# A change to a kernel

A Trainium2 kernel in Tile. Each change is traced through the code before it is run; then its result is given, and at the end why.

## The inputs

From the reference program:

~~~python
D_MODEL = 1024
BATCH = 1
SEQ = 512
DEPTH = 2
CHUNK = 64
HEAD_DIM = 64
SWA_HEADS = 8
SWA_KV_HEADS = 2
SWA_GROUP = SWA_HEADS // SWA_KV_HEADS
SWA_WINDOW = 128
SWA_WIN_CHUNKS = (SWA_WINDOW + CHUNK - 1) // CHUNK
RWKV_HEADS = 4
RWKV_W_RANK = 64
RWKV_A_RANK = 64
RWKV_G_RANK = 128
RWKV_GN_EPS = 64e-5
FOX_HEADS = 4
FOX_BLOCK = 128
DSA_HEADS = 4
IDX_HEADS = 4
IDX_DIM = 64
DSA_TOPK_MAX = 256
DSA_BLOCK = 128
D_FF = 2816
N_EXPERTS = 8
TOP_K = 2
D_FF_EXPERT = 1408
N_DENSE = (DEPTH + 1) // 2
N_MOE = DEPTH // 2
N_BRANCHES = 4
DN_ALPHA = (2 * DEPTH) ** 0.25
DN_BETA = (8 * DEPTH) ** -0.25
LN_EPS = 1e-5
ATTN_SCALE = HEAD_DIM ** -0.5
IDX_SCALE = IDX_DIM ** -0.5
IDX_W_SCALE = IDX_HEADS ** -0.5
SWA_Q = SWA_HEADS * HEAD_DIM
SWA_KV = SWA_KV_HEADS * HEAD_DIM
RWKV_W = RWKV_HEADS * HEAD_DIM
FOX_W = FOX_HEADS * HEAD_DIM
DSA_W = DSA_HEADS * HEAD_DIM
MIX_WIDTHS = (SWA_Q, RWKV_W, FOX_W, DSA_W)
MIX_WIDTH = SWA_Q + RWKV_W + FOX_W + DSA_W
D_IN = sum(IN_GROUPS)
~~~

The reference program's inputs, by name, type and shape:

~~~text
x: float32 [1, 512, 1024]
w_in: float32 [2, 1024, 7368]
swa_sinks: float32 [2, 8]
rwkv_mu: float32 [2, 1024]
rwkv_w0: float32 [2, 256]
rwkv_w_up: float32 [2, 64, 256]
rwkv_a0: float32 [2, 256]
rwkv_a_up: float32 [2, 64, 256]
rwkv_g_up: float32 [2, 128, 256]
rwkv_k_k: float32 [2, 256]
rwkv_k_a: float32 [2, 256]
rwkv_r_k: float32 [2, 4, 64]
rwkv_gn_g: float32 [2, 256]
rwkv_gn_b: float32 [2, 256]
fox_f_bias: float32 [2, 4]
gate_bias: float32 [2, 4, 1024]
w_branch: float32 [2, 1280, 1024]
w_out: float32 [2, 1024, 1024]
ln_g: float32 [2, 2, 1024]
ln_b: float32 [2, 2, 1024]
ffn_w1: float32 [1, 1024, 2816]
ffn_w3: float32 [1, 1024, 2816]
ffn_w2: float32 [1, 2816, 1024]
router_w: float32 [1, 1024, 8]
router_b: float32 [1, 8]
exp_w1: float32 [1, 8, 1024, 1408]
exp_w3: float32 [1, 8, 1024, 1408]
exp_w2: float32 [1, 8, 1408, 1024]
~~~

## The kernel

This version passes the check below. Parts that the changes do not touch are left out, as marked.

~~~python
import math
from contextlib import ExitStack
import numpy as np
import concourse.bass as bass
import concourse.tile as tile
from concourse import mybir
F32 = mybir.dt.float32
F32R = mybir.dt.float32r
BF16 = mybir.dt.bfloat16
I32 = mybir.dt.int32
AF = mybir.ActivationFunctionType
OP = mybir.AluOpType
AX = mybir.AxisListType
PSUM = bass.MemoryType.PSUM
P = 128
T = 512
D = 1024
KB = D // P
TB = T // P
FF = 2816
FB = FF // P
NE = 8
FE = 1408
EB = FE // P
C = 64
NCH = T // C
ALPHA = math.sqrt(2.0)
NEG = -1.0e30
REPL = -3.4e38
INADM = -3.0e38
SWA0, RWKV0, FOX0, DSA0, GATE0 = 0, 768, 1792, 2564, 3272
TAGS = dict(rw=26, qk=10, o=12, pt=7, v=4, x=8, lc=4)
WBUFS = (2, 3)
# ... lines 34 to 39 stand in the diff
NVC = 456
# ... lines 41 to 47 stand in the diff
        self.pp = ctx.enter_context(tc.tile_pool(name="pp", bufs=2, space=PSUM))
        with tc.tile_pool(name="tmpc", bufs=1) as tp:
            self.consts(tp)
        self.scope = ctx.enter_context(ExitStack())
        self.vec = self.scope.enter_context(tc.tile_pool(name="vec", bufs=1))
        self.sp = self.scope.enter_context(tc.tile_pool(name="sp", bufs=2))
        self.rf = self.scope.enter_context(tc.tile_pool(name="rf", bufs=1))
    def tap(self, name, ap):
        if name in self.taps:
            self.nc.sync.dma_start(self.taps[name], ap)
    def ps(self, tag):
        return self.pp.tile([P, 512], F32, name="ps_" + tag, tag=tag, bufs=PTAGS[tag])
    def bt(self, tag, dt=F32):
        return self.rf.tile([P, T], dt, name="bt_" + tag, tag=tag, bufs=TAGS[tag])
    def raw(self):
        return self.wp.tile([P, 1024], F32, name="wraw", tag="wraw", bufs=WBUFS[0])
    def split(self, src, n, tag="w"):
        nc = self.nc
        hi = self.wp.tile([P, 1024], F32R, name="whi", tag="whi", bufs=WBUFS[1])
        lo = self.wp.tile([P, 1024], F32R, name="wlo", tag="wlo", bufs=WBUFS[1])
        shp = src.shape
        h, l = hi[:, :n], lo[:, :n]
# ... lines 70 to 72 left out
        with self.tc.high_priority():
            nc.scalar.copy(h, src)
            nc.vector.tensor_sub(l, src, h.bitcast(F32))
        return h, l
    def load_w(self, src, k, n):
        raw = self.raw()[:, :k * n].rearrange("p (k c) -> p k c", k=k)
        with self.tc.high_priority():
            self.nc.sync.dma_start(raw, src.rearrange("(k p) c -> p k c", p=P))
        return self.split(raw, k * n)
    def mm3(self, ps, wh, wl, xh, xl, start, stop):
        mm = self.nc.tensor.matmul
        mm(ps, wh, xh, start=start, stop=False)
        mm(ps, wh, xl, start=False, stop=False)
        mm(ps, wl, xh, start=False, stop=stop)
    def consts(self, tp):
# ... lines 88 to 90 left out
        nc.gpsimd.affine_select(self.ident, self.ident, pattern=[[1, P]], base=0, channel_multiplier=-1,
                                compare_op=OP.is_equal, fill=0.0)
# ... lines 93 to 100 left out
        nc.gpsimd.affine_select(self.m_causal, self.m_causal, pattern=[[-1, P]], base=0, channel_multiplier=1,
                                compare_op=OP.is_ge, fill=NEG)
        self.tri = cp.tile([P, P], F32, name="tri")
        nc.vector.memset(self.tri, 1.0)
        nc.gpsimd.affine_select(self.tri, self.tri, pattern=[[1, P]], base=0, channel_multiplier=-1,
                                compare_op=OP.is_ge, fill=0.0)
# ... lines 107 to 112 left out
        for half in range(2):
# ... lines 114 to 123 left out
        for par in range(2):
            for r in range(2):
                s = self.m_rw[64 * r:64 * r + 64, par, :]
                ac = 0 if par == 0 else 1
                for cb in range(2):
                    strict = cb == ac
                    sub = s[:, 64 * cb:64 * cb + 64]
                    nc.gpsimd.affine_select(sub, sub, pattern=[[1, 64]], base=-1 if strict else 0,
                                            channel_multiplier=-1, compare_op=OP.is_ge, fill=0.0)
# ... lines 133 to 144 left out
        nc.gpsimd.iota(ii, pattern=[[0, 1]], base=0, channel_multiplier=1)
        nc.gpsimd.iota(jj, pattern=[[1, 64]], base=0, channel_multiplier=0)
# ... lines 147 to 159 left out
        for l in range(6):
            nc.vector.tensor_scalar(t, jqf[:, 0, l], -1.0, 1.0, op0=OP.mult, op1=OP.add)
            nc.vector.tensor_scalar(t, t, iqf[:, 0, l:l + 1], None, op0=OP.mult)
            nc.vector.scalar_tensor_tensor(self.lev[:, l], jqf[:, 1, l], iqf[:, 1, l:l + 1], t,
                                           op0=OP.is_equal, op1=OP.mult)
        self.lev0t = cp.tile([P, 64], F32, name="lev0t")
        nc.vector.tensor_scalar(t, iqf[:, 0, 0:1].to_broadcast([P, 64]), -1.0, 1.0, op0=OP.mult, op1=OP.add)
        nc.vector.tensor_mul(t, t, jqf[:, 0, 0])
        nc.vector.scalar_tensor_tensor(self.lev0t, jqf[:, 1, 0], iqf[:, 1, 0:1], t, op0=OP.is_equal, op1=OP.mult)
# ... lines 169 to 173 left out
    def load_x(self, src):
        self.x = []
        for tb in range(TB):
            xt = [self.bt(self.xtag), self.bt(self.xtag)]
            for h in range(2):
                self.nc.sync.dma_start(xt[h], src[tb * P:(tb + 1) * P, h * 512:(h + 1) * 512])
            self.x.append(xt)
    def store_x(self, tb, dst):
        for h in range(2):
            self.nc.sync.dma_start(dst[tb * P:(tb + 1) * P, h * 512:(h + 1) * 512], self.x[tb][h])
    def new_xt(self):
        self.xh = self.xp.tile([P, KB, T], F32R, name="xh", tag="xh")
        self.xl = self.xp.tile([P, KB, T], F32R, name="xl", tag="xl")
    def transpose_x(self, tb, tags=("mm", "s")):
        nc = self.nc
        ts = slice(tb * P, (tb + 1) * P)
        for hf in range(2):
            pt = self.ps(tags[hf])
            for j in range(4):
                nc.tensor.transpose(pt[:, j * P:(j + 1) * P], self.x[tb][hf][:, j * P:(j + 1) * P], self.ident)
            p3 = pt.rearrange("p (a b) -> p a b", a=4)
            h = self.xh[:, hf * 4:hf * 4 + 4, ts]
            nc.scalar.copy(h, p3)
            nc.vector.tensor_sub(self.xl[:, hf * 4:hf * 4 + 4, ts], p3, h.bitcast(F32))
    def ln_consts(self, layer, which):
        nc = self.nc
        out = []
        for n in ("ln_g", "ln_b"):
            t = [self.bt(self.ctag), self.bt(self.ctag)]
            for h in range(2):
                nc.sync.dma_start(t[h], self.I[n][layer, which:which + 1, h * 512:(h + 1) * 512].to_broadcast([P, 512]))
            out.append(t)
        return out
    def stats(self, tb, half):
# ... lines 208 to 214 stand in the diff
        nc.vector.bn_aggr(mv, self.st[tb].rearrange("p a b -> p (a b)"))
# ... lines 216 to 221 stand in the diff
            nc.vector.scalar_tensor_tensor(x[h], x[h], rs, b[h], op0=OP.mult, op1=OP.add)
    def load_vecs(self, layer):
        nc, I = self.nc, self.I
        rows = self.bt("pt")[0:64, 0:P]
        self.vo = {}
        r = 0
        nc.vector.memset(rows, 0.0)
        for name, src in (("mu", I["rwkv_mu"][layer]), ("w0", I["rwkv_w0"][layer]), ("a0", I["rwkv_a0"][layer]),
                          ("k_k", I["rwkv_k_k"][layer]), ("k_a", I["rwkv_k_a"][layer]),
                          ("r_k", I["rwkv_r_k"][layer].rearrange("h d -> (h d)")),
                          ("gb", I["gate_bias"][layer].rearrange("i d -> (i d)"))):
            n = src.shape[0] // P
            nc.sync.dma_start(rows[r:r + n, :], src.rearrange("(n p) -> n p", p=P))
            self.vo[name] = r
            r += n
        pt = self.ps("r")
        nc.tensor.transpose(pt[:, 0:64], rows, self.ident[0:64, 0:64])
        self.V = self.vec.tile([P, 64], F32, name="V", tag="V")
        nc.vector.tensor_copy(self.V, pt[:, 0:64])
# ... lines 241 to 243 left out
        nc.vector.tensor_scalar(self.V1[:, m:m + 8], self.V[:, m:m + 8], -1.0, 1.0, op0=OP.mult, op1=OP.add)
        self.nsink = self.vec.tile([P, 8], F32, name="nsink", tag="nsink")
        nc.sync.dma_start(self.nsink, I["swa_sinks"][layer:layer + 1, :].to_broadcast([P, 8]))
        nc.vector.tensor_scalar(self.nsink, self.nsink, -1.0, None, op0=OP.mult)
        self.fb = self.vec.tile([P, 4], F32, name="fb", tag="fb")
        nc.sync.dma_start(self.fb, I["fox_f_bias"][layer:layer + 1, :].to_broadcast([P, 4]))
        self.gn = self.vec.tile([P, 2, 256], F32, name="gn", tag="gn")
        nc.sync.dma_start(self.gn[:, 0], I["rwkv_gn_g"][layer:layer + 1, :].to_broadcast([P, 256]))
        nc.sync.dma_start(self.gn[:, 1], I["rwkv_gn_b"][layer:layer + 1, :].to_broadcast([P, 256]))
        self.wa_up = self.vec.tile([P, 256], F32, name="wa_up", tag="wa_up")
        nc.sync.dma_start(self.wa_up[0:64], I["rwkv_w_up"][layer])
        nc.sync.dma_start(self.wa_up[64:128], I["rwkv_a_up"][layer])
        self.g_up = self.vec.tile([P, 256], F32, name="g_up", tag="g_up")
        nc.sync.dma_start(self.g_up, I["rwkv_g_up"][layer])
    def vcol(self, name, g, half=False):
        t = self.V1 if half else self.V
        return t[:, self.vo[name] + g:self.vo[name] + g + 1]
    def load_cols(self, layer, pieces):
        raw = self.raw().rearrange("p (k c) -> p k c", k=KB)
        o = 0
        with self.tc.high_priority():
            for c0, n in pieces:
                self.nc.sync.dma_start(raw[:, :, o:o + n],
                                       self.I["w_in"][layer, :, c0:c0 + n].rearrange("(k p) c -> p k c", p=P))
# ... lines 268 to 271 left out
        ps = self.ps("mm")
# ... lines 273 to 310 left out
    def v_proj(self, layer):
        nc, I = self.nc, self.I
        accs = [self.ps(t) for t in ("s", "t", "o", "mm")]
        w = I["w_in"][layer]
        for q in range(4):
            raw = self.raw()[:, :2 * NVC].rearrange("p (k c) -> p k c", k=2)
# ... lines 317 to 322 left out
            for kk in range(2):
                k = q * 2 + kk
                for tb in range(TB):
                    ts = slice(tb * P, (tb + 1) * P)
# ... lines 327 to 332 left out
        for tb in range(TB):
# ... lines 334 to 337 left out
    def attend(self, s3, nh, nk, nsink=None):
# ... lines 339 to 341 left out
        nm = mx[:, 2:2 + nh]
# ... lines 343 to 360 left out
        pt = self.ps("t")
# ... lines 362 to 370 left out
    def quad(self, b, nk, logits, kblocks, vcol, o, nsink=None):
# ... lines 372 to 391 left out
        ts = slice(b * P, (b + 1) * P)
        for g in range(2):
            self.put_o(o[g], ts, ot[:, g * P:(g + 1) * P])
    def new_o(self, key, tag="o"):
        self.o[key] = self.bt(tag, F32R), self.bt(tag, F32R)
        return self.o[key]
    def put_o(self, o, ts, ps):
        hi, lo = o
# ... lines 400 to 421 left out
        for tb in range(TB):
# ... lines 423 to 429 left out
        for off in (0, 32):
            nc.vector.tensor_sub(lf[:, :, off:off + 4], z[:, 0], z[:, 1])
        cps = self.ps("s")
        for tb in range(TB):
# ... lines 434 to 440 left out
        nc.scalar.activation(cx, cps, AF.Copy, scale=-8.0)
# ... lines 442 to 507 left out
    def rwkv_prep(self, g, r, k, wa, th, bonus):
# ... lines 509 to 517 left out
        for tb in range(TB):
# ... lines 519 to 526 left out
        for tb in range(TB):
# ... lines 528 to 531 left out
        ps = self.ps("r")
        nc.tensor.matmul(ps, self.wa_up[0:64, gs], th[0:64], start=True, stop=True)
        lw = self.bt("rw")
        nc.scalar.activation(lw, ps, AF.Tanh, scale=0.5, bias=self.vcol("w0", g, True))
        nc.vector.tensor_scalar(lw, lw, -0.5 * c, -0.5 * c, op0=OP.mult, op1=OP.add)
        ps = self.ps("r")
        nc.tensor.matmul(ps, self.wa_up[64:128, gs], wa[64:128], start=True, stop=True)
        a = self.bt("rw")
        nc.scalar.activation(a, ps, AF.Tanh, scale=0.5, bias=self.vcol("a0", g, True))
        nc.vector.tensor_scalar(a, a, 0.5, 0.5, op0=OP.mult, op1=OP.add)
        L, e_cur = self.bt("rw"), self.bt("rw")
        for tb in range(TB):
            ts = slice(tb * P, (tb + 1) * P)
# ... lines 545 to 549 left out
        nc.scalar.activation(e_neg, L, AF.Exp, scale=-1.0)
# ... lines 551 to 557 left out
        for q in range(2):
            for par in range(2):
                rows = slice(64 * par, 64 * par + 64)
                s0, s1 = (0, 1) if par == 0 else (1, 0)
                cs = slice(4 * q, 4 * q + 4)
# ... lines 563 to 566 left out
        for tb in range(TB):
# ... lines 568 to 571 left out
    def rwkv(self, layer, pr):
# ... lines 573 to 583 left out
        nc.scalar.activation(gl, gl, AF.Tanh, scale=0.5)
# ... lines 585 to 593 left out
        for tb in range(TB):
            ts = slice(tb * P, (tb + 1) * P)
# ... lines 596 to 600 left out
            for half in range(2):
                src = slice(64 * half, 64 * half + 64)
# ... lines 603 to 613 left out
        for c0 in (0, 4):
# ... lines 615 to 701 left out
            for tb in (c0 // 2, c0 // 2 + 1):
                yps = self.ps("y")
                for half in range(2):
                    ch = 2 * tb + half
                    yr = slice(64 * half, 64 * half + 64)
# ... lines 707 to 717 left out
                    for g in range(2):
                        for par in range(2):
                            rows = slice(64 * par, 64 * par + 64)
                            h = 2 * g + par
                            rs = ARt[g][ch // 4][:, ch % 4, 1 - par]
# ... lines 723 to 744 left out
                ts = slice(tb * P, (tb + 1) * P)
# ... lines 746 to 748 left out
                st = bp.tile([P, 4, 6], F32, name="gst", tag="gst", bufs=2)
                mv = bp.tile([P, 4, 2], F32, name="gmv", tag="gmv", bufs=2)
# ... lines 751 to 753 left out
                rs = bp.tile([P, 4], F32, name="grs", tag="grs", bufs=2)
# ... lines 755 to 776 left out
        ps = self.proj_b(layer, (GATE0 + i * D + c * P, P))
# ... lines 778 to 781 left out
    def merge(self, layer):
        tc, nc, I = self.tc, self.nc, self.I
# ... lines 784 to 792 left out
        for n, (name, i, nkb, r0) in enumerate(order):
            wb = I["w_branch"][layer, r0:r0 + nkb * P, :]
            oh = [self.o[(name, k)][0] for k in range(nkb)]
# ... lines 796 to 803 left out
                ps = self.ps("mm")
# ... lines 805 to 818 left out
        if layer == 1:
            self.scope.close()
            self.xtag, self.ctag = "x", "lc"
            self.sp = self.rf = self.ctx.enter_context(tc.tile_pool(name="mp", bufs=1))
        self.proj_a(lambda k0, nk, c0: I["w_out"][layer, k0 * P:(k0 + nk) * P, c0:c0 + 512], KB,
                    lambda k, ts: (mh[k][:, ts], ml[k][:, ts]), layer, 0)
    def proj_a(self, wsrc, nk, lhs, layer, which):
# ... lines 826 to 829 left out
        def mm(acc, k, tb, h, l):
            ah, al = lhs(k, slice(tb * P, (tb + 1) * P))
            nc.tensor.matmul(acc, ah, h, start=k == 0, stop=False)
            nc.tensor.matmul(acc, ah, l, start=False, stop=False)
            nc.tensor.matmul(acc, al, h, start=False, stop=k == nk - 1)
        def take(tb, half, acc):
            xs = self.x[tb][half]
            nc.vector.scalar_tensor_tensor(xs, xs, ALPHA, acc, op0=OP.mult, op1=OP.add)
            self.stats(tb, half)
        for half in range(2):
# ... lines 840 to 863 left out
        self.xsrc = self.xs[layer * 2 + which]
    def hot(self):
        return self.tc.high_priority(HOT)
# ... lines 867 to 871 left out
    def after(self, layer, which, tb):
        self.store_x(tb, self.xs[layer * 2 + which])
# ... lines 874 to 877 left out
        if f"x{layer}{which}_{tb}" in self.taps:
            for h in range(2):
                self.nc.sync.dma_start(self.taps[f"x{layer}{which}_{tb}"][:, h * 512:h * 512 + 512], self.x[tb][h])
    def hidden(self, w1, w3, nf):
        nc = self.nc
        gh, gl = [], []
        for f in range(nf):
                pss = []
                for w in (w1, w3):
                    h, l = self.load_w(w[:, f * P:(f + 1) * P], KB, P)
                    ps = self.ps("mm")
                    for k in range(KB):
                        self.mm3(ps, h[:, k], l[:, k], self.xh[:, k], self.xl[:, k], k == 0, k == KB - 1)
                    pss.append(ps)
                s = self.bt("pt")
                nc.scalar.activation(s, pss[0], AF.Silu)
                nc.vector.tensor_mul(s, s, pss[1])
                a, b = [self.bt("rw" if i < 26 else "qk" if i < 36 else "o", F32R) for i in (2 * f, 2 * f + 1)]
                nc.scalar.copy(a, s)
                nc.vector.tensor_sub(b, s, a.bitcast(F32))
                gh.append(a)
                gl.append(b)
        return gh, gl
    def ffn(self):
        I = self.I
        gh, gl = self.hidden(I["ffn_w1"][0], I["ffn_w3"][0], FB)
        self.proj_a(lambda k0, nk, c0: I["ffn_w2"][0, k0 * P:(k0 + nk) * P, c0:c0 + 512], FB,
                    lambda k, ts: (gh[k][:, ts], gl[k][:, ts]), 0, 1)
    def moe_raw(self):
        i = self.nraw = getattr(self, "nraw", -1) + 1
        return self.alt("wraw", i, WBUFS[0], F32)
    def alt(self, tag, i, nb, dt):
        n = nb + MBUFS[tag]
# ... lines 911 to 921 stand in the diff
            nc.vector.tensor_sub(lo[:, :n], src, hi[:, :n].bitcast(F32))
        return hi, lo
    def route_begin(self):
        nc, I, mp = self.nc, self.I, self.rf
        self.rw = mp.tile([P, KB, NE], F32, name="rwt")
        nc.sync.dma_start(self.rw, I["router_w"][0].rearrange("(k p) e -> p k e", p=P))
        self.rb = mp.tile([P, NE], F32, name="rb")
        nc.sync.dma_start(self.rb, I["router_b"][0:1, :].to_broadcast([P, NE]))
        it = lambda name, shape, pat, base, cm: (mp.tile([P] + shape, F32, name=name), pat, base, cm)
        self.num = {}
        for name, n, pat, base, cm in (("e", NE, [[1, NE]], 0, 0), ("s", NS, [[1, NS]], 0, 0),
                                       ("t", TB, [[P, TB]], 0, 1)):
            t = mp.tile([P, n], F32, name="num_" + name)
            nc.gpsimd.iota(t, pattern=pat, base=base, channel_multiplier=cm, allow_small_or_imprecise_dtypes=True)
            self.num[name] = t
        new = lambda name, shape: mp.tile([P] + shape, F32, name=name)
        self.tris = mp.tile([P, P], BF16, name="tris")
        nc.vector.memset(self.tris, 1.0)
        nc.gpsimd.affine_select(self.tris, self.tris, pattern=[[1, P]], base=-1, channel_multiplier=-1,
                                compare_op=OP.is_ge, fill=0.0)
        self.ones2 = mp.tile([P, P], BF16, name="ones2")
# ... lines 943 to 949 stand in the diff
                       allow_small_or_imprecise_dtypes=True)
        self.top = new("top", [TB, 8])
        self.idx = mp.tile([P, TB, 8], mybir.dt.uint32, name="idx")
        self.idf = new("idf", [TB, 2])
        self.oh = new("oh", [2, TB, NE])
        self.M = mp.tile([P, TB, NE], BF16, name="M")
        self.cum = new("cum", [TB, NE])
        self.rank = new("rank", [TB, NE])
    def route_tb(self, tb):
        nc, mp = self.nc, self.rf
        xT = mp.tile([P, KB, P], F32, name="xT", tag="xg", bufs=2)
        for hf in range(2):
            pt = self.ps("mm")
            for j in range(4):
                nc.tensor.transpose(pt[:, j * P:(j + 1) * P], self.x[tb][hf][:, j * P:(j + 1) * P], self.ident)
            p3 = pt.rearrange("p (a b) -> p a b", a=4)
            (nc.vector.tensor_copy if hf else nc.scalar.copy)(xT[:, hf * 4:hf * 4 + 4], p3)
        ps = self.ps("r")
        for k in range(KB):
            nc.tensor.matmul(ps[:, 0:NE], xT[:, k], self.rw[:, k], start=k == 0, stop=k == KB - 1)
        lg = mp.tile([P, NE], F32, name="lg", tag="lg", bufs=2)
        nc.vector.tensor_add(lg, ps[:, 0:NE], self.rb)
        nc.vector.max(self.top[:, tb], lg)
        nc.vector.max_index(self.idx[:, tb], self.top[:, tb], lg)
        nc.vector.tensor_copy(self.idf[:, tb], self.idx[:, tb, 0:2])
        for j in range(2):
            nc.vector.tensor_scalar(self.oh[:, j, tb], self.num["e"], self.idf[:, tb, j:j + 1], None, op0=OP.is_equal)
        nc.vector.tensor_add(self.M[:, tb], self.oh[:, 0, tb], self.oh[:, 1, tb])
        ps = self.ps("y")
        for b in range(tb + 1):
            nc.tensor.matmul(ps[:, 0:NE], self.tris if b == tb else self.ones2, self.M[:, b], start=b == 0, stop=b == tb)
        nc.vector.tensor_copy(self.cum[:, tb], ps[:, 0:NE])
        nc.vector.scalar_tensor_tensor(self.rank[:, tb], ps[:, 0:NE], 1.0, self.M[:, tb], op0=OP.add, op1=OP.mult)
    def dispatch(self):
        nc, mp = self.nc, self.rf
# ... lines 985 to 991 stand in the diff
        for e in range(NE):
            oh = mp.tile([P, TB, NS], BF16, name="ohs", tag="ohs", bufs=3)
            for tb in range(TB):
                nc.vector.tensor_scalar(oh[:, tb], self.sb, self.rank[:, tb, e:e + 1], None, op0=OP.is_equal)
            for tb in range(TB):
                nc.tensor.matmul(p2[:, e], oh[:, tb, 0:P], self.pb[:, tb], start=tb == 0, stop=tb == TB - 1,
                                 skip_group_check=True)
            r = 32 * (e % 4)
            for tb in range(TB):
                nc.tensor.matmul(p2[r:r + 32, 8 + e // 4], oh[:, tb, P:NS], self.pb[:, tb], start=tb == 0,
                                 stop=tb == TB - 1, skip_group_check=True)
            if e == 0:
                number(0, 1)
                self.tokens(0)
            if e == 3:
                number(1, 4)
                number(8, 9)
                self.more_tokens(0)
# ... lines 1010 to 1015 stand in the diff
                                          in_offset=bass.IndirectOffsetOnAxis(ap=col, axis=0))
        return t
    def tokens(self, e):
        nc = self.nc
        g = self.gather(self.xsrc, self.tok[:, e:e + 1], "xg")
        self.turn_rows(g, e % 2)
    def turn_rows(self, g, i):
        nc = self.nc
        for hf in range(2):
            pt = self.ps("ry"[hf])
            for j in range(4):
                nc.tensor.transpose(pt[:, j * P:(j + 1) * P], g[:, (hf * 4 + j) * P:(hf * 4 + j + 1) * P], self.ident)
            p3 = pt.rearrange("p (a b) -> p a b", a=4)
            h = self.xe[:, i, 0, hf * 4:hf * 4 + 4]
            nc.scalar.copy(h, p3)
            nc.vector.tensor_sub(self.xe[:, i, 1, hf * 4:hf * 4 + 4], p3, h.bitcast(F32))
    def more_tokens(self, q):
        nc = self.nc
        g = self.gather(self.xsrc, self.tok[:, 8 + q:9 + q], "xo")
        self.xo = self.rf.tile([P, KB, P], F32, name="xo", tag="xo", bufs=1)
        for hf in range(2):
            pt = self.ps("ry"[hf])
            for j in range(4):
                nc.tensor.transpose(pt[:, j * P:(j + 1) * P], g[:, (hf * 4 + j) * P:(hf * 4 + j + 1) * P], self.ident)
            p3 = pt.rearrange("p (a b) -> p a b", a=4)
            (nc.vector.tensor_copy if hf else nc.scalar.copy)(self.xo[:, hf * 4:hf * 4 + 4], p3)
    def triple(self):
        i = self.ntr = getattr(self, "ntr", -1) + 1
        return [self.ps(t) for t in (("mm", "mm", "mm") if i % 2 == 0 else ("s", "t", "o"))]
    def mm3x(self, ps, ah, al, wh, wl, start, stop):
        mm = self.nc.tensor.matmul
# ... lines 1047 to 1068 stand in the diff
                    mm(ps[:, :n], xh[:, k], a, start=k == 0, stop=False)
                    mm(ps[:, :n], xh[:, k], b, start=False, stop=False)
                    mm(ps[:, :n], xl[:, k], a, start=False, stop=k == KB - 1)
                raws.append(r3)
            for i in range(2):
                for j in range(2):
                    q = 32 * (2 * i + j)
                    mm(po[q:q + 32, :n], self.xo[:, k0 + i, r:r + 32], raws[j][:, i], start=k0 == 0,
                       stop=k0 == KB - 2, skip_group_check=True)
        g = self.rf.tile([P, 512], F32, name="g", tag="g", bufs=3)
        with self.tc.high_priority():
            nc.scalar.activation(g[:, :n], pa[:, :n], AF.Silu)
            nc.vector.tensor_mul(g[:, :n], g[:, :n], pb[:, :n])
            go = self.rf.tile([P, 512], F32, name="go", tag="go", bufs=2)
            nc.scalar.copy(go[:, :n], po[:, :n])
        return g, go, c, n
    def turn_main(self, g, c, n, gt):
        nc = self.nc
        nb = n // P
        pt = self.ps("r")
        for j in range(nb):
            nc.tensor.transpose(pt[:, j * P:(j + 1) * P], g[:, j * P:(j + 1) * P], self.ident)
        p3 = pt[:, :n].rearrange("p (a b) -> p a b", a=nb)
        h = gt[:, 0, c * 4:c * 4 + nb]
        with self.tc.high_priority():
            nc.scalar.copy(h, p3)
            nc.vector.tensor_sub(gt[:, 1, c * 4:c * 4 + nb], p3, h.bitcast(F32))
    def turn(self, st):
        nc = self.nc
        g, go, c, n = st
        nb = n // P
        gt, gto = self.gT
        self.turn_main(g, c, n, gt)
        pt = self.ps("y")
        for j in range(nb):
            nc.tensor.matmul(pt[:, j * 64:(j + 1) * 64], go[:, j * P:(j + 1) * P], self.ident64, start=True, stop=True)
        p3 = pt[:, :nb * 64].rearrange("p (a b) -> p a b", a=nb)
        o = gto[:, c * 4:c * 4 + nb]
        with self.tc.high_priority():
            nc.scalar.activation(o, p3[:, :, 0:32], AF.Silu)
            nc.vector.tensor_mul(o, o, p3[:, :, 32:64])
    def new_gT(self):
        self.gT = (self.rf.tile([P, 2, EB, P], F32R, name="gt", tag="gt", bufs=2),
                   self.rf.tile([P, EB, 32], F32, name="gto", tag="gto", bufs=2))
    def down(self, e, gT):
        nc, I = self.nc, self.I
        mm = nc.tensor.matmul
        gt, gto = gT
        p0, p1, po = self.triple()
        for f0 in range(0, EB, 2):
            fs = range(f0, min(EB, f0 + 2))
            raws = []
            for f in fs:
                raw = self.moe_raw()
                with self.tc.high_priority():
                    nc.sync.dma_start(raw, I["exp_w2"][0, e, f * P:(f + 1) * P, :])
                h, l = self.moe_split(raw)
                for hf, ps in enumerate((p0, p1)):
                    a, b = h[:, hf * 512:(hf + 1) * 512], l[:, hf * 512:(hf + 1) * 512]
                    mm(ps, gt[:, 0, f], a, start=f == 0, stop=False)
                    mm(ps, gt[:, 0, f], b, start=False, stop=False)
                    mm(ps, gt[:, 1, f], a, start=False, stop=f == EB - 1)
                raws.append(raw)
            for f, raw in zip(fs, raws):
                for hf in range(2):
# ... lines 1134 to 1139 stand in the diff
            nc.scalar.copy(y[:, 0:512], p0)
            nc.vector.tensor_copy(y[:, 512:], p1)
            nc.gpsimd.dma_start(self.Y[e * P:(e + 1) * P, :], y)
            nc.scalar.copy(yo, po)
        return yo
    def down_more(self, e, yo):
        nc = self.nc
        ps = self.ps("y")
# ... lines 1148 to 1154 stand in the diff
        tc, nc, I, mp = self.tc, self.nc, self.I, self.rf
        mm = nc.tensor.matmul
        new = lambda name, shape, dt=F32: mp.tile([P] + shape, dt, name=name)
        nt = NE * NR
        ps = self.ps("r")
        for b in range(TB):
            mm(ps[:, 0:NE], self.ones2, self.M[:, b], start=b == 0, stop=b == TB - 1)
        cnt = new("cnt", [NE])
        nc.vector.tensor_copy(cnt, ps[:, 0:NE])
        mx = new("cmax", [1])
        nc.vector.tensor_reduce(mx, cnt, op=OP.max, axis=AX.X)
        mxi = new("cmaxi", [1], I32)
        nc.vector.tensor_copy(mxi, mx)
        most = nc.values_load(mxi[0:1, 0:1], min_val=0, max_val=T)
        with tc.If(most > NS):
            num = mp.tile([P, T], F32, name="num_f", tag="g", bufs=3)
            nc.gpsimd.iota(num, pattern=[[1, T]], base=0, channel_multiplier=0, allow_small_or_imprecise_dtypes=True)
            need = new("need", [NE, NR])
            for j in range(NR):
                nc.vector.tensor_scalar(need[:, :, j], cnt, float(-NS - P * j), None, op0=OP.add)
            nc.vector.tensor_scalar(need, need, 0.0, None, op0=OP.max)
            needi = new("needi", [NE, NR], I32)
            nc.vector.tensor_copy(needi, need)
            d_need = dp.tile([1, nt], I32, name="d_need")
            nc.sync.dma_start(d_need, needi[0:1].rearrange("p e j -> p (e j)"))
            tk = self.ps("y")
            for e in range(NE):
                for j in range(NR):
                    oh = mp.tile([P, TB, P], F32, name="ohr", tag="go", bufs=2)
                    nc.vector.scalar_tensor_tensor(oh[:, :, 0:P], num[:, None, 0:P].to_broadcast([P, TB, P]),
                                                   float(1 + NS + P * j),
                                                   self.rank[:, :, e:e + 1].to_broadcast([P, TB, P]), op0=OP.add,
                                                   op1=OP.is_equal)
                    q = e * NR + j
                    for b in range(TB):
                        mm(tk[:, q:q + 1], oh[:, b, 0:P], self.num["t"][:, b:b + 1], start=b == 0, stop=False,
                           skip_group_check=True)
                        mm(tk[:, q:q + 1], oh[:, b, 0:P], self.ones, start=False, stop=b == TB - 1,
                           skip_group_check=True)
            tf = new("tf", [nt])
            nc.vector.tensor_scalar(tf, tk[:, 0:nt], -1.0, None, op0=OP.add)
            t0 = new("t0", [nt])
            nc.vector.tensor_scalar(t0, tf, 0.0, None, op0=OP.max)
            ti = new("ti", [nt], I32)
            nc.vector.tensor_copy(ti, t0)
            d_tf = dp.tile([nt, P], F32, name="d_tf")
# ... lines 1201 to 1219 left out
    def rest_tile(self, e, q, d_tf, d_ti, d_cw, num):
        tc, nc, I, mp = self.tc, self.nc, self.I, self.rf
        mm = nc.tensor.matmul
        new = lambda name, shape, dt=F32: mp.tile([P] + shape, dt, name=name)
        tf, ti, cw = new("q_tf", [1]), new("q_ti", [1], I32), new("q_cw", [TB])
        nc.sync.dma_start(tf, d_tf[bass.ds(q, 1), :].rearrange("o p -> p o"))
        nc.sync.dma_start(ti, d_ti[bass.ds(q, 1), :].rearrange("o p -> p o"))
        nc.sync.dma_start(cw, d_cw[bass.ds(e, 1)].rearrange("o p b -> p (o b)"))
        self.turn_rows(self.gather(self.xsrc, ti, "xg"), 0)
        xh, xl = self.xe[:, 0, 0], self.xe[:, 0, 1]
        gt = mp.tile([P, 2, EB, P], F32R, name="gt", tag="gt", bufs=2)
        for c in range(3):
            n = min(512, FE - c * 512)
            cs = slice(c * 512, c * 512 + n)
            pa, pb, _ = self.triple()
            for w, ps in ((I["exp_w1"], pa), (I["exp_w3"], pb)):
                for k0 in range(0, KB, 2):
                    raw = self.moe_raw()[:, :2 * n]
                    for i in range(2):
                        k = k0 + i
                        nc.sync.dma_start(raw[:, i * n:(i + 1) * n],
                                          w[0, bass.ds(e, 1), k * P:(k + 1) * P, cs].rearrange("o p c -> p (o c)"))
                    h, l = self.moe_split(raw)
                    for i in range(2):
                        k = k0 + i
                        a, b = h[:, i * n:(i + 1) * n], l[:, i * n:(i + 1) * n]
                        self.mm3x(ps[:, :n], xh[:, k], xl[:, k], a, b, k == 0, k == KB - 1)
            g = mp.tile([P, 512], F32, name="g", tag="g", bufs=3)
            nc.scalar.activation(g[:, :n], pa[:, :n], AF.Silu)
            nc.vector.tensor_mul(g[:, :n], g[:, :n], pb[:, :n])
            self.turn_main(g, c, n, gt)
        p0, p1, _ = self.triple()
        for f in range(EB):
            raw = self.moe_raw()
            nc.sync.dma_start(raw, I["exp_w2"][0, bass.ds(e, 1), f * P:(f + 1) * P, :].rearrange("o p c -> p (o c)"))
            h, l = self.moe_split(raw)
            for hf, ps in enumerate((p0, p1)):
                hs = slice(hf * 512, (hf + 1) * 512)
                self.mm3x(ps, gt[:, 0, f], gt[:, 1, f], h[:, hs], l[:, hs], f == 0, f == EB - 1)
        y = mp.tile([P, D], F32, name="yr", tag="yr", bufs=2)
        nc.scalar.copy(y[:, 0:512], p0)
        nc.vector.tensor_copy(y[:, 512:], p1)
        oh = mp.tile([P, T], F32, name="go", tag="go", bufs=2)
        nc.vector.tensor_scalar(oh, num, tf, None, op0=OP.is_equal)
        for b in range(TB):
            for hf in range(2):
                ps = self.ps("ry"[hf])
                mm(ps, oh[:, b * P:(b + 1) * P], y[:, hf * 512:(hf + 1) * 512], start=True, stop=True)
                xs = self.x[b][hf]
                nc.vector.scalar_tensor_tensor(xs, ps, cw[:, b:b + 1], xs, op0=OP.mult, op1=OP.add)
    def slots(self):
# ... lines 1271 to 1290 stand in the diff
        wt = self.wt = new("wt", [TB, 2])
        top = self.top
        nc.vector.tensor_sub(wt[:, :, 1], top[:, :, 1], top[:, :, 0])
        nc.scalar.activation(wt[:, :, 1], wt[:, :, 1], AF.Exp)
        nc.vector.tensor_scalar(wt[:, :, 0], wt[:, :, 1], 1.0, None, op0=OP.add)
        nc.vector.reciprocal(wt[:, :, 0], wt[:, :, 0])
# ... lines 1297 to 1302 stand in the diff
        with self.hot():
            self.dispatch()
# ... lines 1305 to 1313 stand in the diff
            if e + 1 < NE:
                self.tokens(e + 1)
            for c in (1, 2):
                st = self.up(e, c)
                if c == 1:
                    if e > 0:
                        self.down_more(e - 1, yo)
                    self.turn(st)
            last = st
            if e == 3:
# ... lines 1324 to 1354 stand in the diff
        for tb in range(TB):
            n.transpose_x(tb)
        n.mixer(0)
        if stage < 2:
            return
        n.ffn()
        if stage < 3:
            return
        n.mixer(1)
        n.moe(dp)
_INS = ["x", "w_in", "swa_sinks", "rwkv_mu", "rwkv_w0", "rwkv_w_up", "rwkv_a0", "rwkv_a_up", "rwkv_g_up", "rwkv_k_k",
        "rwkv_k_a", "rwkv_r_k", "rwkv_gn_g", "rwkv_gn_b", "fox_f_bias", "gate_bias", "w_branch", "w_out", "ln_g",
        "ln_b", "ffn_w1", "ffn_w3", "ffn_w2", "router_w", "router_b", "exp_w1", "exp_w3", "exp_w2"]
def kernel(**inputs):
    import concourse.bacc as bacc
    from concourse.bass_utils import run_bass_kernel_spmd
    nc = bacc.Bacc("TRN2", target_bir_lowering=False, num_devices=1)
    arrays, args = {}, {}
# ... lines 1373 to 1376 left out
    out = nc.dram_tensor("out_0_dram", (1, T, D), F32, kind="ExternalOutput").ap()
# ... lines 1378 to 1381 left out
~~~

## The check

Each version is built for the chip and then run in the instruction-level simulator with its race detector on. The run must end, and the outputs must be finite and agree with the reference within bounds. A version can fail by a data race, a semaphore race, a deadlock, NaN or inf, wrong values, a read of memory that it has not written, or a refusal by the build. The simulator fills memory that was never written with NaN and refuses most reads of bytes that still belong to an earlier tile. Tile gives a tile its slot at its first write; tiles of one tag take their slots in the order in which the code first writes them, while other ready work may be reordered; a deadlock over slots is found when the kernel is built.

## Change 1, to the kernel above

~~~diff
--- before.py
+++ after.py
@@ -34,6 +34,7 @@
 MBUFS = dict(wraw=4, whi=3, wlo=3)
 NS = 160
 NR = 3
+EARLY = False
 HOT = 1000000
 PTAGS = dict(mm=3, s=1, t=1, o=1, r=1, y=1)
 VC_SWA, VC_FOX, VC_F, VC_DSA, VC_WI = 0, 128, 384, 388, 452
@@ -41,7 +42,7 @@
 class Net:
     def __init__(self, tc, I, out, ctx, taps=None):
         self.tc, self.nc, self.I, self.out, self.taps = tc, tc.nc, I, out, taps or {}
-        self.ctx, self.xtag, self.ctag, self.st = ctx, "pt", "v", {}
+        self.ctx, self.xtag, self.ctag, self.st, self.pre = ctx, "pt", "v", {}, {}
         self.const = ctx.enter_context(tc.tile_pool(name="const", bufs=1))
         self.xp = ctx.enter_context(tc.tile_pool(name="xp", bufs=1))
         self.wp = ctx.enter_context(tc.tile_pool(name="wp", bufs=2))
@@ -208,7 +209,7 @@
         if half == 0:
             self.st[tb] = self.sp.tile([P, 2, 6], F32, name="bst", tag="bst", bufs=4)
         self.nc.vector.bn_stats(self.st[tb][:, half], self.x[tb][half])
-    def layer_norm(self, tb, g, b):
+    def layer_norm(self, tb, g, b, spread=False):
         nc = self.nc
         x = self.x[tb]
         mv = self.sp.tile([P, 2], F32, name="mv", tag="mv", bufs=2)
@@ -216,6 +217,14 @@
         rs = self.sp.tile([P, 1], F32, name="rs", tag="rs", bufs=2)
         nc.vector.tensor_scalar(rs, mv[:, 1:2], 1e-5, None, op0=OP.add)
         nc.gpsimd.tensor_tensor(rs, rs, self.mhalf[:, 0:1], op=OP.pow)
+        if spread:
+            nm = self.sp.tile([P, 1], F32, name="nm", tag="nm", bufs=2)
+            nc.vector.scalar_tensor_tensor(nm, mv[:, 0:1], -1.0, rs, op0=OP.mult, op1=OP.mult)
+            for h in range(2):
+                nc.scalar.activation(x[h], x[h], AF.Identity, scale=rs, bias=nm)
+                nc.vector.tensor_mul(x[h], x[h], g[h])
+                nc.gpsimd.tensor_add(x[h], x[h], b[h])
+            return
         for h in range(2):
             nc.vector.scalar_tensor_tensor(x[h], x[h], mv[:, 0:1], g[h], op0=OP.subtract, op1=OP.mult)
         for h in range(2):
@@ -911,11 +920,12 @@
         if i % n < nb:
             return self.wp.tile([P, 1024], dt, name=tag, tag=tag, bufs=nb)
         return self.rf.tile([P, 1024], dt, name="m" + tag, tag="m" + tag, bufs=MBUFS[tag])
-    def moe_split(self, src):
-        nc = self.nc
-        i = self.nsp = getattr(self, "nsp", -1) + 1
-        hi = self.alt("whi", i, WBUFS[1], F32R)
-        lo = self.alt("wlo", i, WBUFS[1], F32R)
+    def moe_split(self, src, hi=None, lo=None):
+        nc = self.nc
+        if hi is None:
+            i = self.nsp = getattr(self, "nsp", -1) + 1
+            hi = self.alt("whi", i, WBUFS[1], F32R)
+            lo = self.alt("wlo", i, WBUFS[1], F32R)
         n = src.shape[-1]
         with self.tc.high_priority():
             nc.scalar.copy(hi[:, :n], src)
@@ -943,7 +953,8 @@
         nc.vector.memset(self.ones2, 1.0)
         self.sb = mp.tile([P, NS], BF16, name="num_sb")
         nc.vector.tensor_scalar(self.sb, self.num["s"], 1.0, None, op0=OP.add)
-        self.pb = mp.tile([P, TB, 2], BF16, name="num_pb")
+        self.pb = mp.tile([P, TB, 3], BF16, name="num_pb")
+        nc.vector.memset(self.pb[:, :, 2], 1.0)
         nc.gpsimd.iota(self.pb[:, :, 0], pattern=[[0, TB]], base=0, channel_multiplier=1,
                        allow_small_or_imprecise_dtypes=True)
         nc.gpsimd.iota(self.pb[:, :, 1], pattern=[[1, TB]], base=0, channel_multiplier=0,
@@ -985,7 +996,8 @@
         ps = self.ps("o")
         self.tok = mp.tile([P, 10], I32, name="tok")
         tf = mp.tile([P, 10], F32, name="tok_f")
-        p2 = ps[:, 0:20].rearrange("p (e j) -> p e j", j=2)
+        self.own = mp.tile([P, 10], F32, name="own")
+        p2 = ps[:, 0:30].rearrange("p (e j) -> p e j", j=3)
         def number(a, b):
             nc.vector.tensor_scalar(tf[:, a:b], p2[:, a:b, 1], float(P), None, op0=OP.mult)
             nc.vector.tensor_add(self.tok[:, a:b], tf[:, a:b], p2[:, a:b, 0])
@@ -1010,6 +1022,8 @@
             if e == 7:
                 number(4, 8)
                 number(9, 10)
+        nc.vector.tensor_scalar(tf, p2[:, :, 2], -1.0, None, op0=OP.add)
+        nc.vector.tensor_add(self.own, tf, self.tok)
     def gather(self, src, col, name):
         t = self.rf.tile([P, D], F32, name=name, tag="xg", bufs=2)
         self.nc.gpsimd.indirect_dma_start(out=t, out_offset=None, in_=src,
@@ -1047,22 +1061,37 @@
         mm(ps, ah, wh, start=start, stop=False)
         mm(ps, ah, wl, start=False, stop=False)
         mm(ps, al, wh, start=False, stop=stop)
+    def load_up(self, e, c, k0, j, raw=None):
+        key = (e, c, k0, j)
+        if key not in self.pre:
+            n = min(512, FE - c * 512)
+            raw = (raw or self.moe_raw())[:, :2 * n]
+            w = self.I[("exp_w1", "exp_w3")[j]][0, e, k0 * P:(k0 + 2) * P, c * 512:c * 512 + n]
+            with self.tc.high_priority():
+                self.nc.sync.dma_start(raw.rearrange("p (k c) -> p k c", k=2), w.rearrange("(k p) c -> p k c", p=P))
+            return raw, None
+        return self.pre.pop(key)
+    def preload(self, n):
+        mp = self.rf
+        for i in range(n):
+            k0, j = i // 2 * 2, i % 2
+            raw, hi, lo = [mp.tile([P, 1024], F32 if t == "wraw" else F32R, name="m" + t, tag="m" + t, bufs=MBUFS[t])
+                           for t in ("wraw", "whi", "wlo")]
+            raw, _ = self.load_up(0, 0, k0, j, raw)
+            self.pre[(0, 0, k0, j)] = raw, self.moe_split(raw, hi, lo)
     def up(self, e, c):
         nc, I = self.nc, self.I
         mm = nc.tensor.matmul
         n = min(512, FE - c * 512)
-        cs = slice(c * 512, c * 512 + n)
         pa, pb, po = self.triple()
         r = 32 * (e % 4)
         xh, xl = self.xe[:, e % 2, 0], self.xe[:, e % 2, 1]
         for k0 in range(0, KB, 2):
             raws = []
-            for j, (w, ps) in enumerate(((I["exp_w1"], pa), (I["exp_w3"], pb))):
-                raw = self.moe_raw()[:, :2 * n]
+            for j, ps in enumerate((pa, pb)):
+                raw, hl = self.load_up(e, c, k0, j)
                 r3 = raw.rearrange("p (k c) -> p k c", k=2)
-                with self.tc.high_priority():
-                    nc.sync.dma_start(r3, w[0, e, k0 * P:(k0 + 2) * P, cs].rearrange("(k p) c -> p k c", p=P))
-                h, l = self.moe_split(raw)
+                h, l = hl or self.moe_split(raw)
                 for i in range(2):
                     k = k0 + i
                     a, b = h[:, i * n:(i + 1) * n], l[:, i * n:(i + 1) * n]
@@ -1134,6 +1163,8 @@
                     q = 32 * (2 * (f % 2) + hf)
                     mm(po[q:q + 32], gto[:, f], raw[:, hf * 512:(hf + 1) * 512], start=f < 2, stop=f >= EB - 2,
                        skip_group_check=True)
+        if e == NE - 1:
+            return p0, p1, po
         y = self.rf.tile([P, D], F32, name="yr", tag="yr", bufs=2)
         yo = self.rf.tile([P, 512], F32, name="yo", tag="yo", bufs=1)
         with self.tc.high_priority():
@@ -1148,7 +1179,7 @@
         nc.tensor.matmul(ps[0:64], self.ident64, yo, start=True, stop=True)
         ys = self.rf.tile([64, 512], F32, name="ys", tag="ys", bufs=2)
         nc.vector.tensor_copy(ys, ps[0:64])
-        r = NE * P + 32 * e
+        r = (NE - 1) * P + 32 * e
         for hf in range(2):
             nc.gpsimd.dma_start(self.Y[r:r + 32, hf * 512:(hf + 1) * 512], ys[32 * hf:32 * hf + 32])
     def rest(self, dp):
@@ -1271,20 +1302,23 @@
         nc, mp = self.nc, self.rf
         new = lambda name, shape: mp.tile([P] + shape, F32, name=name)
         off = new("off", [NE])
-        nc.vector.tensor_scalar(off, self.num["e"], 32.0 - P, float(NE * P - P), op0=OP.mult, op1=OP.add)
+        nc.vector.tensor_scalar(off, self.num["e"], 32.0 - P, float((NE - 2) * P), op0=OP.mult, op1=OP.add)
         s = new("slot", [TB, NE])
         t = new("slot_t", [TB, NE])
+        keep = new("keep", [TB, NE])
         bc = lambda a: a[:, None].to_broadcast([P, TB, NE])
+        nc.vector.tensor_scalar(keep, self.cum, float(NS), None, op0=OP.is_lt)
+        nc.vector.memset(keep[:, :, NE - 1:NE], 0.0)
         nc.vector.scalar_tensor_tensor(s, bc(self.num["e"]), float(P), self.cum, op0=OP.mult, op1=OP.add)
         nc.vector.scalar_tensor_tensor(t, self.cum, float(P), bc(off), op0=OP.is_ge, op1=OP.mult)
         nc.vector.tensor_add(s, s, t)
-        nc.vector.scalar_tensor_tensor(s, self.cum, float(NS), s, op0=OP.is_lt, op1=OP.mult)
+        nc.vector.tensor_mul(s, s, keep)
         sf = new("slot_f", [2, TB])
         kp = new("slot_k", [2, TB])
         for j in range(2):
             nc.vector.tensor_mul(t, self.oh[:, j], s)
             nc.vector.tensor_reduce(sf[:, j], t, op=OP.add, axis=AX.X)
-            nc.vector.scalar_tensor_tensor(t, self.cum, float(NS), self.oh[:, j], op0=OP.is_lt, op1=OP.mult)
+            nc.vector.tensor_mul(t, self.oh[:, j], keep)
             nc.vector.tensor_reduce(kp[:, j], t, op=OP.add, axis=AX.X)
         self.slot = mp.tile([P, 2, TB], I32, name="slot_i")
         nc.vector.tensor_copy(self.slot, sf)
@@ -1297,6 +1331,59 @@
         nc.vector.tensor_mul(wt[:, :, 1], wt[:, :, 1], wt[:, :, 0])
         self.wk = new("wk", [TB, 2])
         nc.vector.tensor_mul(self.wk, wt, kp.rearrange("p j t -> p t j"))
+        self.wl = new("wl", [TB])
+        t2 = new("wl2", [TB])
+        nc.vector.tensor_mul(self.wl, self.oh[:, 0, :, NE - 1], wt[:, :, 0])
+        nc.vector.tensor_mul(t2, self.oh[:, 1, :, NE - 1], wt[:, :, 1])
+        nc.vector.tensor_add(self.wl, self.wl, t2)
+    def take_rows(self):
+        nc = self.nc
+        for tb in range(TB):
+            for j in range(2):
+                t = self.gather(self.Y, self.slot[:, j, tb:tb + 1], "yg")
+                for half in range(2):
+                    xs = self.x[tb][half]
+                    nc.vector.scalar_tensor_tensor(xs, t[:, half * 512:(half + 1) * 512], self.wk[:, tb, j:j + 1], xs,
+                                                   op0=OP.mult, op1=OP.add)
+    def last_begin(self):
+        nc, mp = self.nc, self.rf
+        num = mp.tile([P, T], F32, name="num_t", tag="go", bufs=2)
+        nc.gpsimd.iota(num, pattern=[[1, T]], base=0, channel_multiplier=0, allow_small_or_imprecise_dtypes=True)
+        ido = mp.tile([P, 2], F32, name="ido")
+        nc.vector.memset(ido, -1.0)
+        for h in range(2):
+            for i in range(2):
+                r = 32 * (2 * i + h)
+                nc.vector.tensor_copy(ido[r:r + 32, h:h + 1], self.own[96:128, 9:10])
+        self.ohl = []
+        for n, col in enumerate((self.own[:, NE - 1:NE], ido[:, 0:1], ido[:, 1:2])):
+            t = mp.tile([P, T], F32R, name="ohl", tag="g", bufs=3)
+            nc.vector.tensor_scalar(t, num, col, None, op0=OP.is_equal)
+            self.ohl.append(t)
+    def last(self, pss, g, b):
+        nc, mp = self.nc, self.rf
+        mm = nc.tensor.matmul
+        hl = []
+        for n, ps in enumerate(pss):
+            t = mp.tile([P, 2, 512], F32R, name="yl", tag="xg" if n == 2 else "yr", bufs=2)
+            nc.scalar.copy(t[:, 0], ps)
+            nc.vector.tensor_sub(t[:, 1], ps, t[:, 0].bitcast(F32))
+            hl.append(t)
+        tags = ("r", "y", "s", "t", "o", "mm", "mm", "mm")
+        for tb in range(TB):
+            ts = slice(tb * P, (tb + 1) * P)
+            for half in range(2):
+                ps = self.ps(tags[tb * 2 + half])
+                a, o = self.ohl[0][:, ts], self.ohl[1 + half][:, ts]
+                mm(ps, a, hl[half][:, 0], start=True, stop=False)
+                mm(ps, a, hl[half][:, 1], start=False, stop=False)
+                mm(ps, o, hl[2][:, 0], start=False, stop=False)
+                mm(ps, o, hl[2][:, 1], start=False, stop=True)
+                xs = self.x[tb][half]
+                nc.vector.scalar_tensor_tensor(xs, ps, self.wl[:, tb:tb + 1], xs, op0=OP.mult, op1=OP.add)
+                self.stats(tb, half)
+            self.layer_norm(tb, g, b, spread=True)
+            self.store_x(tb, self.out)
     def moe(self, dp):
         nc, I, mp = self.nc, self.I, self.rf
         self.xe = self.xp.tile([P, 2, 2, KB, P], F32R, name="xe", tag="xh")
@@ -1305,9 +1392,12 @@
         for tb in range(TB):
             for half in range(2):
                 nc.scalar.mul(self.x[tb][half], self.x[tb][half], ALPHA)
+        self.slots()
+        if EARLY:
+            self.preload(3)
+            self.rest(dp)
         self.new_gT()
         st = self.up(0, 0)
-        self.slots()
         for e in range(NE):
             gT = self.gT
             self.turn(st)
@@ -1324,31 +1414,24 @@
                 self.more_tokens(1)
             if e + 1 < NE:
                 st = self.up(e + 1, 0)
+            else:
+                self.take_rows()
+                g, b = self.ln_consts(1, 1)
             self.turn(last)
+            if e == NE - 1:
+                self.last_begin()
             yo = self.down(e, gT)
-            self.new_gT()
-        self.down_more(NE - 1, yo)
-        self.rest(dp)
-        g, b = self.ln_consts(1, 1)
-        for tb in range(TB):
-            for j in range(2):
-                t = self.moe_raw()
-                nc.gpsimd.indirect_dma_start(out=t, out_offset=None, in_=self.Y,
-                                             in_offset=bass.IndirectOffsetOnAxis(ap=self.slot[:, j, tb:tb + 1], axis=0))
-                for half in range(2):
-                    xs = self.x[tb][half]
-                    nc.vector.scalar_tensor_tensor(xs, t[:, half * 512:(half + 1) * 512], self.wk[:, tb, j:j + 1], xs,
-                                                   op0=OP.mult, op1=OP.add)
-                    if j:
-                        self.stats(tb, half)
-            self.layer_norm(tb, g, b)
-            self.store_x(tb, self.out)
+            if e + 1 < NE:
+                self.new_gT()
+        if not EARLY:
+            self.rest(dp)
+        self.last(yo, g, b)
 def build(tc, I, out, taps=None, stage=99):
     with ExitStack() as ctx:
         n = Net(tc, I, out, ctx, taps)
         dp = ctx.enter_context(tc.tile_pool(name="dp", bufs=1, space=bass.MemoryType.DRAM))
         n.xs = [dp.tile([T, D], F32, name=f"xs{i}") for i in range(3)]
-        n.Y = dp.tile([NE * NS, D], F32, name="Y")
+        n.Y = dp.tile([(NE - 1) * NS, D], F32, name="Y")
         n.xsrc = I["x"][0]
         n.load_x(n.xsrc)
         n.new_xt()
~~~

### Trace

1. The hunks in order.
 - `EARLY = False`: a new flag.
 - `self.pre`: a new dict.
 - `layer_norm(spread)`: adds tile `nm` (tag `nm`, pool `sp`) and puts steps on ScalarE and GpSimd.
 - `moe_split`: optional `hi`, `lo`.
 - `pb`: [P, TB, 3], with a ones column.
 - `dispatch`: `p2` goes from 20 to 30 columns of the `o` bank; new `own` [P, 10].
 - `load_up`, `preload` and `up`: the weight load is refactored.
 - `down`: for e = 7 it returns three PSUM tiles.
 - `down_more`: base row becomes (NE-1)*P.
 - `slots`: new `off` constant, `keep`, `wl`, `wl2`.
 - New `take_rows`, `last_begin` (tags `go`, `g`) and `last` (tags `yr`, `xg`, all PSUM tags).
 - `moe`: `slots` moves earlier; `take_rows`, `ln_consts` and `last_begin` sit in trip e = 7; `rest` follows the loop, then `last`.
 - `Y`: (NE-1)*NS rows.

2. `pb` and `own`. The memset writes column 2 before dispatch. Each one-hot matmul now gives N = 3, and `p2` has 10 groups of 3, 30 fp32, inside one 2 KiB bank. Column 2 counts the tokens in a slot: 1 if occupied, else 0. `tf = count - 1`, and `own = tf + tok`: the token number if occupied, -1 if empty. The groups 8 and 9 are written by e // 4 on all four quadrants. `number(4, 8)` and `number(9, 10)` run before `own`. Closed.

3. Do the rows of `Y` fit? `Y` has 7*160 = 1120 rows. Main rows for e = 0..6 are 0..895. The extra rows start at 896 + 32e; the last is 896 + 192 + 31 = 1119. In `slots`, for cum >= 128: 128e + cum + 768 - 96e = 32e + cum + 768, which at cum = 128 is 896 + 32e. Both agree. Expert 7 gets keep = 0, hence slot 0 with weight 0, and row 0 is written by expert 0. Closed.

4. Are all `Y` rows written, in code order, before `take_rows`? `down(6)` writes main rows in trip 6. In trip 7, at c == 1, `down_more(6, yo)` writes the last extra rows. The `else` branch with `take_rows` follows the c loop. Closed by `self.down_more(e - 1, yo)` preceding it.

5. `load_up` with EARLY False: `self.pre` is empty, so the raw slice and `None` return, and `hl or self.moe_split(raw)` splits as before. `preload` is never called. Closed.

6. `last_begin` in trip 7. `num` takes tag `go` (2 slots). The tiles of `up(7, 1)` and `up(7, 2)` have been read by `turn(st)` and `turn(last)` already. The three `ohl` tiles take tag `g` with `bufs=3`: they replace the `g` tiles of `up(7, 0..2)`, all turned by then. So the build can place them. After this all three `g` slots belong to `ohl`.
 The `ido` rows: `r = 32 * (2 * i + h)` matches `q = 32 * (2 * (f % 2) + hf)` in `down`, and expert 7's extra tokens sit at partitions 96..127 of column 9. The indexing closes. Each copy has a single SBUF input, so no two-input quadrant rule is touched.

7. When are the `ohl` slots given back? Their readers are the matmuls in `last`: `a, o = self.ohl[0][:, ts], self.ohl[1 + half][:, ts]`, for every tb. `last(yo, g, b)` is written after `self.rest(dp)`, because `if not EARLY: self.rest(dp)` comes first. What does `rest` write under tag `g`? Inside `with tc.If(most > NS)`, the first statement is `num = mp.tile([P, T], F32, name="num_f", tag="g", bufs=3)`, filled by `nc.gpsimd.iota(num, ...)`. Here `mp` is `self.rf`, the same pool as the `mp` of `last_begin`, with the same tag and bufs.
 So `num_f` is the fourth tile after a full set of three. It needs the slot of some `ohl` tile, and all three are read only by `last`.

8. Could the matmuls of `last` be moved ahead of the If and free the slot? The first one writes `self.ps("r")`, tag `r`, one bank. `rest` writes an `r` tile for `cnt`, and inside the If `rest_tile` writes further ones: `turn_main` uses `self.ps("r")`, `turn_rows` uses `self.ps("ry"[hf])`. The `r` and `y` tiles of `last` come after these in code order, and tiles of one tag are first written in that order. `ohl[0]` is read for every tb, tb = 0 through `r` and `y` among them, so it cannot be freed before the If. `ohl[1]` and `ohl[2]` are read at tb = 0 into `r` (half 0) and `y` (half 1), also behind the If. The operands `hl` need tag `yr` too, whose tile `y` in `rest_tile` precedes them.
 The If is scheduled as a unit, so its iota cannot slide behind `last` either. The cycle is: `num_f` waits for an `ohl` release, the release waits for `last`, and `last` waits for tiles inside the If.

9. A second place: PSUM held by `down(7)`. The triple counter: `up(0, 0)` is index 0. Trip 0 uses 1, 2, 3 for `up` and 4 for `down`; each of trips 0..6 uses four. Trip 7 uses 29 and 30 for `up`, and 31 for `down(7)`, which is odd: tags `s`, `t`, `o`, one bank each. `return p0, p1, po` leaves them unread until `nc.scalar.copy(t[:, 0], ps)` in `last`.
 In `rest_tile`, c = 0 takes index 32 (`mm`), and c = 1 takes index 33 with `pa` on `s` and `pb` on `t`. Those writes need the banks of `p0` and `p1`. The `yl` copies that would free them land in tag `yr`, behind `rest_tile`'s `y` tile, which itself comes after c = 1. The same shape of cycle holds. The lines that call `rest_tile` are left out, but the `g` cycle of step 7 does not depend on them.

10. Does the data decide it? The If is a runtime branch, but its instructions are traced and allotted slots whenever the kernel is built, whether or not any expert exceeds 160 tokens. In the old `moe`, `rest` followed `down_more(NE - 1, yo)`, and every `g` tile and triple had been consumed by then; the change removes that property. With `EARLY` True, `rest` would stand before these tiles, but the flag is False.

11. Remaining places. `layer_norm(spread)` computes x*rs - mean*rs, then times g plus b, which equals the old formula; `nm` is [P, 1] and written first. `ln_consts` takes four `lc` tiles from four slots. `xg` holds the gathers and the third `yl`, each released by its readers in turn. `wl` sums the two weights for expert 7; tokens past rank 160 match no `own` entry and are left to `rest`. The growth in SBUF is a few hundred bytes of small tiles. No earlier failure appears here.

12. Weighing: the `g` cycle is certain on any schedule and is met while slots are allotted at build time. The PSUM cycle over `s` and `t` is of the same kind. No value, race or NaN question is reached before it. The forecast is a deadlock over slots found at build: `num_f` in `rest` waits for the `ohl` tiles that only `last`, after `rest`, releases.

Verdict before the run: it deadlocks (chance of passing: 4 in 100).

### Result

The version deadlocked.

~~~text
DeadlockException: Deadlock detected!
Tile num_f_18439 (needed by I-18438, BassTileConditionalBlock from kernel.py::1200) is waiting for a slot of tag 'g' of pool 'mp' (bufs=3); all of that tag's slots are held by ohl_18250, ohl_18252, ohl_18254.
If the tiles on a line above must be live at the same time, raise bufs= for their tag or give some of them another tag.
  line 1461, in kernel: with tile.TileContext(nc) as tc:
~~~

## Trying a fix

Steps 7 and 8 found this: `num_f_18439`, needed by the conditional block, waits for tag `g` (`bufs=3`), held by three `ohl` tiles until `last`. `rest` must precede `last_begin` and `down(7)`, which also ends step 9's cycle. Unused `preload` likewise holds split tiles across `rest`.

~~~diff
--- before.py
+++ after.py
@@ -1395,6 +1395,6 @@
         self.slots()
         if EARLY:
+            self.rest(dp)
             self.preload(3)
-            self.rest(dp)
         self.new_gT()
         st = self.up(0, 0)
@@ -1420,10 +1420,10 @@
             self.turn(last)
             if e == NE - 1:
+                if not EARLY:
+                    self.rest(dp)
                 self.last_begin()
             yo = self.down(e, gT)
             if e + 1 < NE:
                 self.new_gT()
-        if not EARLY:
-            self.rest(dp)
         self.last(yo, g, b)
 def build(tc, I, out, taps=None, stage=99):
~~~

After `turn(last)` every `g`, `go` and PSUM triple is consumed, so `num_f` gets a slot and `ohl` follows it. `rest_tile` overwrites `xe[:, 0]`, last read by expert 6. The new risk is `gt`: expert 7 keeps one of two slots across the If, leaving one for `rest_tile`, which needs one at a time. No tile total grows. Left-out lines of `rest` and the untested values of `last` remain the doubt; passing is likely. Chance of passing: 83 in 100.

The patched version passed the check.

The run confirms that `rest` before `last_begin` cures the deadlock; the patched version was not run on a chip. The try's "must" is too strong: the message also offers more `bufs` or another tag, which were not tried. That `rest_tile` needs one `gt` slot at a time follows from its printed body, which makes one such tile and alone reads it; how it is called stands in left-out lines, on which step 9's cycle rests. The swap under `EARLY` never ran; there `rest_tile` would still overwrite `xe[:, 0]`, filled by `tokens(0)`. The If block now precedes `down(7)` in code order.

## Why change 1 failed

A slot returns only after its tile's last reader. Tiles of one tag are first written in code order, as the check states, while other ready work may be reordered; so a tile whose last reader is written after a call and waits for a tile inside that call's If, which is scheduled as a unit, cannot free a slot that the If needs. Before the change, every `g` tile was read before `rest`, and expert 7's result had left PSUM.

On a chip. The build stops while the instructions are being ordered, so no program exists and nothing reaches a chip.

The trace in hindsight. The forecast of a deadlock was right. Steps 7 and 8 decided it. One clause is false: step 9 ends by saying that the `g` cycle does not depend on the left-out lines. The printed `tk` on `y` holds back `ohl[0]` and `ohl[2]`, but `ohl[1]` is read only into `r`, `s`, `o` and `mm` tiles, none of which the printed code of the block writes except through `rest_tile`, whose call is left out. The recount agrees: 7*160 = 1120 rows, last extra row 1119, 30 columns of `p2`, triple index 31 for `down(7)` on `s`, `t`, `o`. Step 9's PSUM cycle rests on the left-out lines that call `rest_tile`, and so does step 8's remark on `yr`; the message names only `g`, so the runs do not show that second cycle. The patched version does not have it, since `rest` there precedes `down(7)`. The first result settles step 10's point that the If block gets slots at build time.

To carry over. When a change makes tiles that outlive a later call, check every tag that call also uses, including inside a runtime `If`, for slots that only code after the call can free while that code itself waits for a tile of the call.
